# A change to a kernel

A Trainium2 kernel in raw Bass. Each change is traced through the code before it is run; then its result is given, and at the end why.

## The inputs

From the reference program:

~~~python
D_MODEL = 1024
BATCH = 1
SEQ = 256
DEPTH = 2
N_META = 16
D_ATTN = D_MODEL // 2
D_RNN = D_MODEL - D_ATTN
N_HEADS = 8
QK_NOPE = 64
QK_ROPE = 32
QK_HEAD = QK_NOPE + QK_ROPE
V_HEAD = D_ATTN // N_HEADS
Q_LORA = 384
KV_LORA = 256
ROPE_BASE = 10000.0
N_RNN_BLOCKS = 8
RNN_BLOCK = D_RNN // N_RNN_BLOCKS
CONV_W = 4
LRU_C = 8.0
D_FF = 2816
N_EXPERTS = 8
TOP_K = 2
D_FF_EXPERT = 1408
Q_BLOCK = 128
EPS = 1e-6
N_DENSE = (DEPTH + 1) // 2
N_MOE = DEPTH // 2
SPLITS = (Q_LORA, Q_LORA + KV_LORA, Q_LORA + KV_LORA + QK_ROPE, Q_LORA + KV_LORA + QK_ROPE + D_RNN)
D_IN = Q_LORA + KV_LORA + QK_ROPE + 2 * D_RNN
kernel_name = "hymba_mla_rglru_moe_trunk"
~~~

The reference program's inputs, by name, type and shape:

~~~text
x: float32 [1, 256, 1024]
positions: int32 [1, 256]
meta_tokens: float32 [16, 1024]
norm_mix_g: float32 [2, 1024]
w_in: float32 [2, 1024, 1696]
q_norm_g: float32 [2, 384]
w_uq: float32 [2, 384, 768]
kv_norm_g: float32 [2, 256]
w_ukv: float32 [2, 256, 1024]
q_head_g: float32 [2, 96]
k_head_g: float32 [2, 96]
conv_w: float32 [2, 4, 512]
conv_b: float32 [2, 512]
w_a: float32 [2, 8, 64, 64]
b_a: float32 [2, 512]
w_i: float32 [2, 8, 64, 64]
b_i: float32 [2, 512]
lru_lambda: float32 [2, 512]
attn_out_g: float32 [2, 512]
rnn_out_g: float32 [2, 512]
w_out: float32 [2, 1024, 1024]
norm_ffn_g: float32 [2, 1024]
ffn_w_gate: float32 [1, 1024, 2816]
ffn_w_up: float32 [1, 1024, 2816]
ffn_w_down: float32 [1, 2816, 1024]
router_w: float32 [1, 1024, 8]
moe_w_gate: float32 [1, 8, 1024, 1408]
moe_w_up: float32 [1, 8, 1024, 1408]
moe_w_down: float32 [1, 8, 1408, 1024]
~~~

## The kernel

This version passes the check below. Parts that the changes do not touch are left out, as marked.

~~~python
import concourse.bass as bass
from concourse import mybir
from concourse.alu_op_type import AluOpType as ALU
from contextlib import ExitStack, contextmanager
import numpy as np
F32 = mybir.dt.float32
F32R = mybir.dt.float32r
I32 = mybir.dt.int32
U32 = mybir.dt.uint32
ACT = mybir.ActivationFunctionType
AX = mybir.AxisListType
P = 128
D = 1024
KD = D // P
SEQ, NMETA = 256, 16
T = SEQ + NMETA
DEPTH = 2
DH2 = D // 2
CH = DH2 // P
NH, NOPE, ROPE = 8, 64, 32
# ... lines 21 to 27 left out
FC = FF // P
# ... lines 29 to 31 left out
TILES = [(0, NMETA), (NMETA, P), (NMETA + P, P)]
# ... lines 33 to 78 left out
def tiles(l):
    return (0, 1, 2) if l < DEPTH - 1 else (1, 2)
# ... lines 81 to 83 left out
    def __init__(self, bank, order, before, per_order=0, per_before=0):
        self.bank, self.order, self.before = bank, order, before
# ... lines 86 to 92 left out
        self.order, self.before, self.blocks, self.turn = 0, [0] * 8, {}, 0
    def add(self, name, bank=None):
        if bank is None:
            bank, self.turn = self.turn % 4, self.turn + 1
        self.blocks[name] = Block(bank, self.order, self.before[bank])
        self.order += 1
        self.before[bank] += 1
# ... lines 100 to 109 left out
    def link(self, ins):
        ins.then_inc(self.sem, 1)
        self.n += 1
        self.eng.wait_ge(self.sem, self.base + self.n)
# ... lines 114 to 124 left out
W_IN_COLS = [(0, QL), (QL, KVL + ROPE), (XR0, GC), (XR0 + GC, GC), (XR0 + DH2, GC), (XR0 + DH2 + GC, GC)]
CHUNK_OF_IN = [0, 1, 2, 3, 6, 7]
UQ, UKV, WO = 4, 5, 8
W_IN_PIECES = [(0, m * P, P) for m in range(QC)] + [(1, 0, P), (1, P, P), (1, KVL + ROPE - QKH, QKH)]
W_IN_PIECES += [(j, m * P, P) for j in range(2, 6) for m in range(2)]
# ... lines 130 to 139 stand in the diff
FF0, FFS0 = PER_MIX, MIX_SPLIT
MOE0, MOES0 = MIX0[1] + PER_MIX, SPLIT0[1] + MIX_SPLIT
def plan_blocks():
# ... lines 143 to 148 left out
    for l in range(DEPTH):
        def add(*name, bank=None):
            pl.add((l, *name), bank)
        for k, (n, c) in enumerate(IN_BLOCKS[:N_IN - CH]):
# ... lines 153 to 174 left out
        add("qkss", bank=4)
        add("gt", 0, bank=5)
# ... lines 177 to 196 stand in the diff
                pl.add(("ut", 0, 0), 4)
                pl.add(("ut", 1, 0), 6)
        if l == 0:
            for j, b in enumerate((0, 1, 2, 3)):
# ... lines 201 to 220 left out
META = NH
def items(t):
    return (META,) if t == 0 else tuple(range(NH + 1))
# ... lines 224 to 229 left out
for _l in range(DEPTH):
    for _name in [("att", _t) for _t in tiles(_l)] + ["n2"] * _l:
# ... lines 232 to 237 left out
MIXHI = [0, CH * (len(tiles(0)) + 1)]
def build(nc, ins, out):
    pl = plan_blocks()
    B = pl.blocks
    x, positions, meta = ins["x"], ins["positions"], ins["meta_tokens"]
    with ExitStack() as ctx:
        def sem(name):
            return ctx.enter_context(nc.semaphore(name))
        def sb(name, shape, dt=F32, to=ctx):
            return to.enter_context(nc.sbuf_tensor(name, shape, dt))
# ... lines 248 to 252 left out
        vrow = sb("vrow", [P, P])
        vec = sb("vec", [P, P])
# ... lines 255 to 261 stand in the diff
        ulo = sb("ulo", [P, KD, T], F32R)
        one = sb("one", [P, 1])
# ... lines 264 to 267 left out
        rv = sb("rv", [P, 5])
# ... lines 269 to 275 left out
        rr = sb("rr", [P, T])
        rsb = sb("rsb", [P, T])
        nsp4 = sb("nsp4", [P, DEPTH * CH])
        scr = sb("scr", [P, 32])
# ... lines 280 to 282 left out
        gt = sb("gt", [P, CH, T], to=mixer)
        xc = sb("xc", [P, CH, T], to=mixer)
        ta = sb("ta", [P, CH, T], to=mixer)
# ... lines 286 to 290 left out
        other = ExitStack()
# ... lines 292 to 303 left out
        other = ExitStack()
# ... lines 305 to 368 left out
        squares = sem("squares")
# ... lines 370 to 386 left out
        b_done = sem("b_done")
        gt_done = sem("gt_done")
        gsq_done = sem("gsq_done")
        ginner = sem("ginner")
        gtanh = sem("gtanh")
        rnn_done = sem("rnn_done")
# ... lines 393 to 397 left out
        rn_root = sem("rn_root")
        rn_done = sem("rn_done")
        qscale_done = sem("qscale_done")
        sc_done = sem("sc_done")
# ... lines 402 to 446 left out
        def fill(eng, b, i=0):
            if b.before or b.per_before:
                if isinstance(b.emptied(i), int) and b.emptied(i) == 0:
                    return
                eng.wait_ge(emptied[b.bank], b.emptied(i))
        def bank(b, rows=slice(0, P), cols=slice(0, T)):
            return ps[rows, b.bank, cols]
        FFB = B["ff0", 0].order
        def piece_used(s):
            for l in range(DEPTH):
# ... lines 457 to 459 left out
                if N_IN <= j < MIX_SPLIT:
                    return B[l, "wo", j - N_IN].ready()
# ... lines 462 to 467 left out
        def mix_piece(l, j):
            if j < N_IN:
# ... lines 470 to 472 left out
            n, m = divmod(j - N_IN, 2)
# ... lines 474 to 483 left out
                return MOE0 + n, piece_of(MOE0 + n, 4, w, 0, w)[:, 2 * m:2 * m + 2, :]
            return MOE0 + n, piece_of(MOE0 + n, 2 if n == 11 else 3, D, m * 512, 512)
# ... lines 486 to 492 stand in the diff
            return rnh[:, kk - CH, rows], rnl[:, kk - CH, rows]
        def matmul3(pe, dst, w, xs, start, stop, swap=False):
# ... lines 495 to 505 left out
        def _(sp):
            def freed(n, need_lo=None, need_filled=None):
                if need_lo is not None:
                    sp.wait_ge(lo_done, need_lo)
                if need_filled is not None:
# ... lines 511 to 575 left out
            def expert_loads(done):
                with sp.Fori(0, NE) as e:
                    for j in range(PER_EXPERT):
# ... lines 579 to 585 left out
                        else:
                            k0, k = ((0, 3), (3, 3), (6, 3), (9, 2))[j - 8]
# ... lines 588 to 602 left out
        def _(pool):
# ... lines 604 to 637 left out
            def power(ap):
                n[0] += 1
                pool.wait_ge(var_done, n[0])
                pool.tensor_tensor(ap, ap, mhalf[0:ap.shape[0], :].to_broadcast(list(ap.shape)), ALU.pow)\
                    .then_inc(rstd_done, 1)
# ... lines 643 to 660 left out
            for l in range(DEPTH):
                pool.wait_ge(lat_done, 5 * l + 5)
                many = ckv[:, :, 0:NMETA].rearrange("p k (o n) -> p k o n", o=1).to_broadcast([P, KVC, NH, NMETA])
# ... lines 664 to 666 left out
                pool.wait_ge(emptied[b.bank], b.before + 1)
                own = con[:, C_OWN:C_OWN + NH].rearrange("p (h o) -> p h o", o=1).to_broadcast([P, NH, VH])
# ... lines 669 to 682 stand in the diff
                        pool.tensor_tensor(qT[:, 0, NMETA:T], qT[:, 0, NMETA:T], qT[:, m, NMETA:T], ALU.add)\
                            .then_inc(nsum_done, 1)
                        pool.wait_ge(nsum_done, m)
                    power(rv[:, 3:5])
        @block.scalar
# ... lines 688 to 696 stand in the diff
            act.dma_start(xin[0:NMETA, 0, :], meta).then_inc(x_in[0], 16)
            act.wait_ge(zeroed, 1)
            for name, (first, per) in ROWS.items():
# ... lines 700 to 703 left out
                elif per > 1:
# ... lines 705 to 708 left out
            mark()
            def split(s, land, src, i=0, chunks=0):
# ... lines 711 to 716 left out
                elif s >= SPL:
                    act.wait_ge(filled, piece_used(s - SPL) + 2 * chunks * i)
                act.activation(placed(whi, s, src), src, ACT.Copy).then_inc(hi_done, 1)
            def mix(l, *js):
                for j in js:
                    split(SPLIT0[l] + j, *mix_piece(l, j))
# ... lines 723 to 727 left out
            def chunk(phase, c, c0, split_it=True):
                act.wait_ge(h_done, KD * phase + c + 1)
                l, g = divmod(phase, 2)
                if split_it:
                    act.activation(uhi[:, c, c0:T], hT[:, c, c0:T], ACT.Copy,
                                   scale=col(("norm_mix_g", "norm_ffn_g")[g], l, c)).then_inc(uhi_done, 1)
                dst = u32 if split_it else qT
                act.activation(dst[:, c, c0:T], hT[:, c, c0:T], ACT.Square).then_inc(nsq_done, 1)
            def root_all(b, dst, n, done):
                act.wait_ge(filled, b.ready())
                act.activation(dst, bank(b), ACT.Sqrt, bias=eps[:, :], scale=1.0 / n).then_inc(emptied[b.bank], 1)
                act.wait_ge(emptied[b.bank], b.before + 1)
                mark().then_inc(done, 1)
            def root_rows(b, rows):
# ... lines 742 to 745 left out
                mark().then_inc(rows_root, 1)
            def first_high(c):
                act.wait_ge(h_done, c + 1)
                act.activation(uhi[:, c, :], hT[:, c, :], ACT.Copy, scale=col("norm_mix_g", 0, c)).then_inc(uhi_done, 1)
            def first_squares(cs):
                for c in cs:
                    act.activation(u32[:, c, :], hT[:, c, :], ACT.Square).then_inc(nsq_done, 1)
            def tables():
# ... lines 754 to 758 left out
                act.activation(spt[:, 1, :], spt[:, 0, :], ACT.Exp, scale=-1.0).then_inc(splus_e, 1)
# ... lines 760 to 768 left out
            for l in range(DEPTH):
# ... lines 770 to 776 left out
                for k, (name, c) in enumerate(IN_BLOCKS[:N_IN - CH]):
                    if (name, c) == ("xr", 1):
                        root_rows(B[l, "latss"], 2)
                    if name == "xr" and c == 0:
                        act.wait_ge(cq_raw, 6 * l + 6)
                        act.activation(u32[:, 0:QC, :], cq[:, :, :], ACT.Square).then_inc(squares, 1)
                        act.activation(u32[:, QC:QC + KVC, :], ckv[:, :, :], ACT.Square).then_inc(squares, 1)
                        act.activation(kr[NOPE:QKH, 2, :], kr[NOPE:QKH, 0, :], ACT.Square).then_inc(krsq_done, 1)
# ... lines 785 to 787 left out
                def queries(hs):
                    r = slice(0, QKH)
                    for h in hs:
# ... lines 791 to 793 left out
                        act.activation(u32[r, h, :], bank(b, r), ACT.Square).then_inc(emptied[b.bank], 1)
# ... lines 795 to 803 left out
                mark().then_inc(ti_done, 1)
                act.wait_ge(vec_done, 2)
                def decays():
# ... lines 807 to 810 left out
                    for c in range(CH):
                        n = l * CH + c
                        act.activation(ta[:, c, :], ta[:, c, :], ACT.Tanh, bias=sp4[:, n:n + 1], scale=sp4[:, n:n + 1])\
                           .then_inc(th_done, 1)
                queries(range(NH // 2, NH))
                for h in range(NH):
# ... lines 817 to 819 left out
                    act.activation(kT[r, h, :], bank(b, r), ACT.Copy)
                    act.activation(ksq[r, h, :], bank(b, r), ACT.Square).then_inc(emptied[b.bank], 1)
                mark().then_inc(ksq_done, 1)
                act.wait_ge(xc_done, CH * (l + 1))
                decays()
                for t in range(3):
                    take(B[l, "v", t], vt[:, t, :], cols=slice(0, DH2))
                act.wait_ge(s_done, l + 1)
                act.activation(ta[:, :, :], ta[:, :, :], ACT.Sqrt, scale=0.25).then_inc(root_done, 1)
# ... lines 829 to 831 left out
                for t in range(3):
                    n = TILES[t][1]
# ... lines 834 to 842 stand in the diff
                    act.activation(scores[t][0:n, h, 0:keys], scores[t][0:n, h, 0:keys], ACT.Exp,
                                   bias=small[0:n, t, 1, h:h + 1], accum_out=small[0:n, t, 2, h:h + 1]).then_inc(exp_done, 1)
                def turned(t, h):
                    b = B[l, "p", t, h]
                    act.wait_ge(filled, b.ready())
                    if h >= 2:
                        act.wait_ge(pv_done, SUMS0[l, t] + h - 1)
                    act.activation(pT[:, 1, 0:t * P], ps[:, b.bank, 0:t * P], ACT.Copy).then_inc(emptied[b.bank], 1)
                def out_high(t):
                    lead, n = TILES[t]
                    b = B[l, "ot", t]
                    act.wait_ge(filled, b.ready())
                    for c in range(CH):
                        act.activation(mx[:, 0, c, lead:lead + n], ps[:, b.bank, c * P:c * P + n], ACT.Copy,
                                       scale=col("attn_out_g", l, c)).then_inc(mixhi, 1)
                def rn_high():
# ... lines 859 to 889 stand in the diff
                        mix(l, N_IN + SPL + m)
                    if m >= SPL and l == 0:
                        ff(m - SPL)
                    chunk(2 * l + 1, m, c0, split_it=l == 0)
                if l == 0:
                    act.wait_ge(n2_filled, 1)
                    act.activation(rsb[:, :], ps[:, 4, 0:T], ACT.Sqrt, bias=eps[:, :], scale=1.0 / D).then_inc(n2_root, 1)
                    def tanh_gate(k):
                        act.wait_ge(gs_done, k)
                        act.activation(tff[:, :, :], gsf[:, :, :], ACT.Tanh, scale=0.5).then_inc(sgff, 1)
                    with act.Fori(0, 5) as i:
                        for g in range(2):
# ... lines 902 to 908 left out
                            act.activation(ahi[:, bass.ds(4 * i + 2 * g, 2), :], aff[:, :, :], ACT.Copy).then_inc(ahi_done, 1)
# ... lines 910 to 915 left out
                    act.activation(ahi[:, 20:22, :], aff[:, :, :], ACT.Copy).then_inc(ahi_done, 1)
# ... lines 917 to 927 left out
            act.activation(rr[0:NE, 0:SEQ], ps[0:NE, b.bank, 0:SEQ], ACT.Copy).then_inc(emptied[b.bank], 1)
            act.wait_ge(emptied[b.bank], b.before + 1)
            mark().then_inc(lgs_done, 1)
            w(0, 0, 0)
            for hf in range(2):
                for t in range(2):
                    act.wait_ge(filled, B["ut", t, hf].ready())
                    act.wait_ge(rstd_done, POWERS[1, "n2"])
                    act.activation(uhi[:, :, :].rearrange("p k t -> p (k t)")[:, t * D + hf * 512:t * D + hf * 512 + 512],
                                   ps[:, B["ut", t, hf].bank, :], ACT.Copy, scale=rv[:, t + 3:t + 4]).then_inc(tok_hi, 1)
            w(0, 0, 1, 2)
            def experts(p):
                e0 = NE * p
                base = [XB[b] * NE * p - 2 for b in range(2)]
                def tokens(low, i):
                    for b in range(4):
                        act.wait_ge(xg_full, 8 * PAIRS * p + 4 * low + b + 1 + 8 * i)
                        act.activation((xel if low else xeh)[:, 2 * b:2 * b + 2, :, :],
                                       ps[:, b, :].rearrange("p (k h n) -> p k h n", k=2, h=2), ACT.Copy).then_inc(xg_free, 1)
                def result(n_used):
                    act.wait_ge(w_used, n_used)
                    act.activation(yhi[:, :], ps[:, 4:6, :].rearrange("p b n -> p (b n)"), ACT.Copy).then_inc(yhi_done, 1)
                def expert(e, gathers, more, first=False):
                    n0 = [base[bk] + XB[bk] * e for bk in range(2)]
                    used = W0 + EP * (e + e0)
                    def sigmoid(hf, width):
                        act.wait_ge(w_used, used + 8 * hf + 4)
                        act.activation(sg[:, 0:2 * width].rearrange("p (b n) -> p b n", b=2), ps[:, 0:2, 0:width],
                                       ACT.Tanh, scale=0.5).then_inc(sg_done, 1)
                    def turned(k0, bks):
                        for bk, cnt, blk in bks:
                            act.wait_ge(xr_full[bk], n0[bk] + blk)
                            act.activation(heh[:, k0:k0 + cnt, :], ps[:, 6 + bk, 0:cnt * P].rearrange("p (k n) -> p k n", k=cnt),
                                           ACT.Copy).then_inc(xr_hi[bk], 1)
                            k0 += cnt
# ... lines 963 to 966 left out
                    if first and not p:
                        act.wait_ge(top_done, 1)
                        act.activation(rtmp[:, 1, 0:2], rtmp[:, 0, 0:2], ACT.Exp).then_inc(topx, 1)
# ... lines 970 to 1009 left out
        def _(dve):
# ... lines 1011 to 1026 left out
            def mix(l, *js):
                for j in js:
                    lo(SPLIT0[l] + j, *mix_piece(l, j))
            def ff(c, i=0, chunks=0):
                lo(FFS0 + c, *ff_piece(c), i, chunks)
            def rows(l, name, n):
                dve.wait_ge(rows_root, ROWS_DONE[l, name])
                dve.reciprocal(rr[0:n, :], rr[0:n, :]).then_inc(rows_done, 1)
# ... lines 1035 to 1039 left out
            def turned_in(c):
# ... lines 1041 to 1043 left out
                dve.engine_nop().then_inc(h_done, 1)
# ... lines 1045 to 1050 left out
            dve.engine_nop().then_inc(vec_done, 1)
# ... lines 1052 to 1058 left out
            for l in range(DEPTH):
# ... lines 1060 to 1065 left out
                def scaled(name, c):
                    b = B[l, name, c]
                    r = slice(NOPE, QKH) if name == "kr" else slice(0, P)
                    dst = {"q": cq[:, c % QC, :], "kv": ckv[:, c % KVC, :], "kr": kr[r, 0, :], "xr": xr[:, c, CONV - 1:],
                           "gt": gt[:, c, :]}[name]
                    dve.wait_ge(filled, b.ready())
                    dve.tensor_tensor(dst, bank(b, r), rsb[r, :], ALU.mult).then_inc(emptied[b.bank], 1)
                    dve.wait_ge(emptied[b.bank], b.before + 1)
                for k, (name, c) in enumerate(IN_BLOCKS[:N_IN - CH]):
# ... lines 1075 to 1077 left out
                    if name != "xr":
                        dve.engine_nop().then_inc(cq_raw, 1)
# ... lines 1080 to 1082 left out
                    if (name, c) == ("xr", 2):
                        for bc, lat, g, cs in (("cqbc", cq, "q_norm_g", QC), ("kvbc", ckv, "kv_norm_g", KVC)):
# ... lines 1085 to 1089 left out
                            dve.engine_nop().then_inc(emptied[b.bank], 1)
# ... lines 1091 to 1102 left out
                link(dve.scalar_tensor_tensor(tb[:, :, :], tb[:, :, :], 1.0, xc[:, :, :], ALU.add, ALU.mult))
# ... lines 1104 to 1121 left out
                link(dve.tensor_tensor(gt[:, :, :], decay, decay, ALU.mult))
                dve.scalar_tensor_tensor(ta[:, :, :], gt[:, :, :], 1.0, ta[:, :, :], ALU.add, ALU.mult).then_inc(s_done, 1)
                dve.wait_ge(root_done, l + 1)
                dve.tensor_tensor(tb[:, :, :], tb[:, :, :], ta[:, :, :], ALU.mult).then_inc(b_done, 1)
                dve.wait_ge(b_done, l + 1)
# ... lines 1127 to 1133 stand in the diff
                    if h == 0:
                        dve.wait_ge(ksq_done, l + 1)
# ... lines 1136 to 1144 stand in the diff
                    keys = lead + n
                    m0 = C_MASK + T - P - lead
                    for h in range(NH):
                        b = B[l, "s", t, h]
                        dve.wait_ge(filled, b.ready())
                        q = dve.tensor_tensor_reduce(out=scores[t][0:n, h, 0:keys], in0=ps[0:n, b.bank, 0:keys],
                                                     in1=con[0:n, m0:m0 + keys], scale=rt[0:n, t, h:h + 1],
                                                     scalar=-3e38, op0=ALU.add, op1=ALU.max,
                                                     accum_out=small[0:n, t, 0, h:h + 1])
                        q.then_inc(emptied[b.bank], 1)
                    dve.wait_ge(emptied[b.bank], b.before + 1)
                    dve.tensor_scalar(small[0:n, t, 1, :], small[0:n, t, 0, :], -1.0, None, ALU.mult).then_inc(sc_done, 1)
                def turned(t, h):
                    b = B[l, "p", t, h]
                    cols = t * P if h < META else TILES[t][1]
                    dve.wait_ge(filled, b.ready())
                    if t and h >= 2:
                        dve.wait_ge(pv_done, SUMS0[l, t] + h - 1)
                    dve.tensor_copy(pT[:, 0, 0:cols], ps[:, b.bank, 0:cols]).then_inc(emptied[b.bank], 1)
                def averages(t):
                    n = TILES[t][1]
                    o = osb[0:n, t % 2, :]
                    dve.wait_ge(exp_done, NH * (len(tiles(0)) * l + tiles(l).index(t) + 1))
                    link(dve.reciprocal(small[0:n, t, 3, :], small[0:n, t, 2, :]))
                    b = B[l, "o", t]
                    dve.wait_ge(filled, b.ready())
                    dve.tensor_tensor(o.rearrange("p (h d) -> p h d", h=NH), ps[0:n, b.bank, :].rearrange("p (h d) -> p h d", h=NH),
                                      small[0:n, t, 3, :].rearrange("p (h o) -> p h o", o=1).to_broadcast([n, NH, VH]), ALU.mult)\
                       .then_inc(emptied[b.bank], 1)
                    dve.wait_ge(emptied[b.bank], b.before + 1)
                    junk = kr[0:n, :, :].rearrange("p a t -> p (a t)")[:, 0:DH2]
                    link(dve.tensor_tensor_reduce(out=junk, in0=o, in1=o, scale=1.0, scalar=0.0, op0=ALU.mult, op1=ALU.add,
                                                  accum_out=small[0:n, t, 4, 1:2]))
                    dve.tensor_scalar(rv[0:n, t:t + 1], small[0:n, t, 4, 1:2], 1.0 / DH2, EPS, ALU.mult, ALU.add)\
                       .then_inc(var_done, 1)
                def normed(t):
                    n = TILES[t][1]
                    dve.wait_ge(rstd_done, POWERS[l, ("att", t)])
                    dve.tensor_scalar(osb[0:n, t % 2, :], osb[0:n, t % 2, :], rv[0:n, t:t + 1], None, ALU.mult)\
# ... lines 1184 to 1190 stand in the diff
                    lead, n = TILES[t]
                    b = B[l, "ot", t]
# ... lines 1193 to 1199 left out
                def rn_scaled(cs):
                    dve.wait_ge(rn_done, l + 1)
                    for c in cs:
                        dve.scalar_tensor_tensor(tb[:, c, c0:T], xc[:, c, c0:T], col("rnn_out_g", l, c),
                                                 rr[:, c0:T], ALU.mult, ALU.mult).then_inc(rg_done, 1)
                def rn_low():
                    for c in range(CH):
# ... lines 1207 to 1251 stand in the diff
                for m in range(KD):
                    b = B[l, "wo", m]
# ... lines 1254 to 1257 left out
                    dve.engine_nop().then_inc(h_done, 1)
                    if l:
                        dve.tensor_scalar(u32[:, m, c0:T], hT[:, m, c0:T], col("norm_ffn_g", l, m), None, ALU.mult)\
                           .then_inc(u_done, 1)
                    if m < SPL:
                        mix(l, N_IN + SPL + m)
                    elif l == 0:
# ... lines 1265 to 1267 left out
                if l == 0:
                    dve.wait_ge(n2_root, 1)
                    dve.reciprocal(rsb[:, :], rsb[:, :]).then_inc(rsb_done, 1)
                    def group(banks, k, gate_at, m, lows):
# ... lines 1272 to 1275 left out
                        dve.engine_nop().then_inc(gs_done, 1)
# ... lines 1277 to 1285 left out
                        dve.engine_nop().then_inc(aff_done, 1)
# ... lines 1287 to 1290 left out
                    dve.engine_nop().then_inc(alo_done, 1)
# ... lines 1292 to 1301 left out
                    for m in range(KD):
# ... lines 1303 to 1306 left out
                        dve.engine_nop().then_inc(emptied[b.bank], 1)
# ... lines 1308 to 1331 left out
            dve.tensor_scalar(rv[:, 3:5], ps[:, b.bank, 0:2], 1.0 / D, EPS, ALU.mult, ALU.add).then_inc(var_done, 1)
            dve.engine_nop().then_inc(emptied[b.bank], 1)
# ... lines 1334 to 1365 left out
            dve.engine_nop().then_inc(tok_lo, 1)
            dve.engine_nop().then_inc(hact_done, 1)
            dve.engine_nop().then_inc(gate_read, 1)
# ... lines 1369 to 1374 left out
            dve.tensor_tensor(rtmp[:, 0, 0:2], rtmp[:, 0, 0:2], rv[:, 3:5], ALU.mult).then_inc(top_done, 1)
            def shares():
# ... lines 1377 to 1389 left out
                for bk in range(2):
                    dve.engine_nop().then_inc(xr_free[bk], 1)
            def experts(p):
# ... lines 1393 to 1405 left out
                def expert(e, hot_next, more, first=False):
# ... lines 1407 to 1409 left out
                    def turned(k0, bks, k):
                        for bk, cnt, blk in bks:
                            dve.wait_ge(xr_hi[bk], hbase[bk] + k + XH[bk] * e)
                            dve.tensor_tensor(hel[:, k0:k0 + cnt, :], ps[:, 6 + bk, 0:cnt * P].rearrange("p (k n) -> p k n", k=cnt),
                                              heh[:, k0:k0 + cnt, :].bitcast(F32), ALU.subtract).then_inc(xr_free[bk], 1)
                            k0 += cnt
# ... lines 1416 to 1474 left out
            dve.engine_nop().then_inc(acc_done, 1)
        @block.tensor
        def _(pe):
# ... lines 1478 to 1508 left out
            def dense_block(b, s, ks, n, c0, x_of, row0=0, start=True, stop=True, wait_x=None):
                chunk_ready(s)
                for kk in ks:
                    if wait_x is not None:
# ... lines 1513 to 1521 left out
            for l in range(DEPTH):
                c0 = first_token(l)
                def w_in_block(k):
                    name, c = IN_BLOCKS[k]
                    b = B[l, name, c]
                    fill(pe, b)
                    dense_block(b, SPLIT0[l] + k, range(KD), W_IN_PIECES[k][2], 0, normed_in,
                                wait_x=2 * KD * l if k == 0 else None).then_inc(filled, 1)
                for k, (name, c) in enumerate(IN_BLOCKS[:N_IN - CH]):
                    w_in_block(k)
                    if k == 0:
                        b = B[l, "n1ss"]
                        fill(pe, b)
                        pe.wait_ge(nsq_done, 2 * KD * l + KD)
                        total(b.bank, u32, KD).then_inc(filled, 1)
# ... lines 1537 to 1543 stand in the diff
                        pe.wait_ge(rows_done, ROWS_DONE[l, "lat"])
                        for row, bc in enumerate(("cqbc", "kvbc")):
                            b = B[l, bc]
                            fill(pe, b)
                            spread(b.bank, row, 2).then_inc(filled, 1)
                def queries(hs):
# ... lines 1550 to 1553 left out
                    for h in hs:
                        b = B[l, "uq", h]
                        fill(pe, b)
# ... lines 1557 to 1562 left out
                for kind, name in enumerate(("wa", "wi")):
                    for c in range(CH):
                        b = B[l, name, c]
                        fill(pe, b)
                        pe.wait_ge(xc_done, CH * l + c + 1)
                        pe.matmul(bank(b), gdiag[:, kind, c, :], xc[:, c, :], start=True, stop=True).then_inc(filled, 1)
# ... lines 1569 to 1605 left out
                fill(pe, b)
# ... lines 1607 to 1611 left out
                def source(c):
                    return u32[:, c, :] if c < NH else ksq[:, c - NH, :] if c < 2 * NH else kr[:, 2, :]
                sums(b.bank, source, parts).then_inc(filled, 1)
                w_in_block(N_IN - CH)
                pe.wait_ge(rows_done, ROWS_DONE[l, "qk"])
                b = B[l, "qrt"]
                fill(pe, b)
                for t, (lead, n) in enumerate(TILES):
                    q = pe.transpose(ps[0:n, b.bank, NH * t:NH * t + NH], rr[0:NH, lead:lead + n], ident[0:NH, 0:NH])
                q.then_inc(filled, 1)
                for h in range(NH):
# ... lines 1623 to 1630 stand in the diff
                    for h in range(NH):
                        b = B[l, "s", t, h]
                        fill(pe, b)
                        kb = B[l, "kbc", h]
# ... lines 1635 to 1647 stand in the diff
                            fill(pe, b)
                            if h == META:
                                pe.wait_ge(pm_done, turn + 1)
                                q = pe.transpose(ps[:, b.bank, 0:n], pm[0:n, t % 2, :], ident[0:n, 0:n])
                            else:
                                pe.wait_ge(exp_done, NH * turn + h + 1)
                                for j in range(t):
                                    kl = NMETA + j * P
                                    q = pe.transpose(ps[:, b.bank, j * P:(j + 1) * P], scores[t][0:n, h, kl:kl + P], ident)
                            q.then_inc(filled, 1)
                        if i:
                            g = its[i - 1]
                            b = B[l, "p", t, g]
                            pe.wait_ge(emptied[b.bank], b.before + 1)
                            if g == META:
                                pe.wait_ge(v0_done, l + 1)
                                pe.matmul(ps[0:n, o, :], pT[:, 0, 0:n], vt[:, 0, :], start=(t == 0), stop=True,
                                          skip_group_check=True).then_inc(filled, 1)
                            else:
                                for j in range(t):
                                    q = pe.matmul(ps[0:n, o, g * VH:(g + 1) * VH], pT[:, g % 2, j * P:(j + 1) * P],
                                                  vt[:, j + 1, g * VH:(g + 1) * VH], start=(g == 0 and j == 0), stop=False,
                                                  skip_group_check=True)
                                q.then_inc(pv_done, 1)
                def out_turned(t):
                    n = TILES[t][1]
                    b = B[l, "ot", t]
                    fill(pe, b)
                    pe.wait_ge(on_done, len(tiles(0)) * l + tiles(l).index(t) + 1)
                    for c in range(CH):
                        q = pe.transpose(ps[:, b.bank, c * P:c * P + n], osb[0:n, t % 2, c * P:(c + 1) * P], ident[0:n, 0:n])
                    q.then_inc(filled, 1)
# ... lines 1680 to 1693 stand in the diff
                    b = B["lgT"]
                    if c == 0:
                        fill(pe, b)
                        pe.wait_ge(rw_in, 16)
                    pe.wait_ge(u_done, c + 1)
                    q = pe.matmul(ps[0:NE, b.bank, 0:SEQ], rw[:, c, :], u32[:, c, NMETA:T], start=(c == 0), stop=(c == KD - 1))
                    if c == KD - 1:
                        q.then_inc(filled, 1)
                    for t in range(2):
                        b = B["ut", t, c // 4]
                        lead, n = TILES[t + 1]
                        if c % 4 == 0:
                            fill(pe, b)
                        q = pe.transpose(ps[:, b.bank, c % 4 * P:c % 4 * P + P], u32[:, c, lead:lead + n], ident)
                        if c % 4 == 3:
                            q.then_inc(filled, 1)
                pe.wait_ge(rnlo, l + 1)
                for m in halves:
# ... lines 1712 to 1718 stand in the diff
                    if m not in halves:
                        fill(pe, b)
                    dense_block(b, SPLIT0[l] + N_IN + m, range(CH) if m in halves else range(KD), P, c0, mix_in,
# ... lines 1722 to 1724 left out
                if l == 1:
                    b = B[l, "n2ss"]
                    fill(pe, b)
                    pe.matmul(ps[0:1, b.bank, 511:512], one[:, :], one[:, :], start=True, stop=True).then_inc(w_used, W0)
# ... lines 1729 to 1732 left out
                    for t in range(2):
                        lead, n = TILES[t + 1]
                        for c in (0, KD - 1):
                            q = pe.matmul(ps[:, b.bank, t:t + 1], qT[:, c, lead:lead + n], one[:, :], start=(c == 0),
# ... lines 1737 to 1739 left out
                    fill(pe, b)
# ... lines 1741 to 1744 left out
                else:
                    def group(banks, s, per, i, emp):
                        for m in range(4):
# ... lines 1748 to 1757 left out
                            if not per and m == 0:
                                pe.wait_ge(emptied[4], B["ff", 0].before)
                                pe.wait_ge(nsq_done, 2 * KD)
                                total(4, u32, KD).then_inc(n2_filled, 1)
# ... lines 1762 to 1766 left out
                    def down(m, hf):
                        b = B["dn", m % 4]
                        k0 = hf * FC // 2
# ... lines 1770 to 1953 left out
~~~

## The check

Each version is built for the chip and then run in the instruction-level simulator with its race detector on. The run must end, and the outputs must be finite and agree with the reference within bounds. A version can fail by a data race, a semaphore race, a deadlock, NaN or inf, wrong values, a read of memory that it has not written, or a refusal by the build. The simulator fills memory that was never written with NaN and refuses most reads of bytes that still belong to an earlier tile.

## Change 1, to the kernel above

~~~diff
--- before.py
+++ after.py
@@ -130,10 +130,11 @@
 IN_BLOCKS = [("q", c) for c in range(QC)] + [("kv", 0), ("kv", 1), ("kr", 0)]
 IN_BLOCKS += [("xr", c) for c in range(CH)] + [("gt", c) for c in range(CH)]
 N_IN = len(W_IN_PIECES)
-ATTENTION = [[("scores", 0), ("scores", 1), ("values", 0), ("scores", 2), ("out", 0), ("values", 1), ("rnss", None),
-              ("out", 1), ("values", 2), ("out", 2)],
-             [("scores", 1), ("scores", 2), ("values", 1), ("rnss", None), ("out", 1), ("values", 2),
-              ("out", 2)]]
+ATTENTION = [[("scores", 0), ("scores", 1), ("gt", 1), ("meta", 0), ("gt", 2), ("values", 0), ("gt", 3), ("scores", 2),
+              ("values", 1), ("out", 0), ("rnss", None), ("values", 2), ("out", 1), ("out", 2)],
+             [("scores", 1), ("gt", 1), ("gt", 2), ("gt", 3), ("scores", 2), ("values", 1), ("rnss", None),
+              ("values", 2), ("out", 1), ("out", 2)]]
+GT_BANK = (5, 7, 4, 7)
 N_FF = 2 * (FF // GC) + KD
 MIX0 = [0, PER_MIX + N_FF]
 SPLIT0 = [0, MIX_SPLIT + 2 * N_FF]
@@ -177,20 +178,23 @@
         add("qrt", bank=4)
         for h in range(NH):
             add("kbc", h)
-        for c in range(1, CH):
-            add("gt", c, bank=(5, 6, 7, 5)[c])
         for what, t in ATTENTION[l]:
             if what == "scores":
                 for h in range(NH):
                     add("s", t, h)
+            elif what == "gt":
+                add("gt", t, bank=GT_BANK[t])
+            elif what == "meta":
+                add("p", t, META, bank=6)
             elif what == "values":
-                for h in items(t):
-                    add("p", t, h, bank=6 + h % 2)
+                if t:
+                    for h in items(t):
+                        add("p", t, h, bank=6 + h % 2)
                 add("o", t, bank=5)
             elif what == "out":
                 add("ot", t, bank=4)
             else:
-                add(what, bank=4)
+                add(what)
         for m in range(KD):
             add("wo", m, bank=None if l == 0 else m % 3)
             if l and m == 4:
@@ -255,7 +259,6 @@
         hT = sb("hT", [P, KD, T])
         u32 = sb("u32", [P, KD, T])
         other = ExitStack()
-        score1 = sb("score1", [P, NH, T], to=other)
         score2 = sb("score2", [P, NH, T], to=other)
         other.close()
         uhi = sb("uhi", [P, KD, T], F32R)
@@ -486,7 +489,7 @@
         def placed(ring, s, src):
             k, n = src.shape[1], src.shape[2]
             return ring[:, s % SPL, 0:k * n].rearrange("p (k c) -> p k c", k=k)
-        scores = [u32, score1, score2]
+        scores = [u32, u32[:, :, NMETA:], score2]
         def mix_in(kk, rows):
             if kk < CH:
                 return mx[:, 0, kk, rows], mx[:, 1, kk, rows]
@@ -669,14 +672,23 @@
                 v0 = vt[:, 0, :].rearrange("p (h d) -> p h d", h=NH)
                 pool.tensor_tensor(v0, v0, own, ALU.mult).then_inc(v0_done, 1)
                 pool.wait_ge(v0_done, l + 1)
-                for t in tiles(l):
+                def metas(t):
                     m = TILES[t][1]
                     turn = len(tiles(0)) * l + tiles(l).index(t)
                     pool.wait_ge(exp_done, NH * (turn + 1))
                     pool.tensor_copy(pm[0:m, t % 2, :].rearrange("p (h n) -> p h n", h=NH), scores[t][0:m, :, 0:NMETA])\
                         .then_inc(pm_done, 1)
                     pool.wait_ge(pm_done, turn + 1)
-                    power(rv[0:m, t:t + 1])
+                def average_power(t):
+                    power(rv[0:TILES[t][1], t:t + 1])
+                if l == 0:
+                    metas(0)
+                metas(1)
+                if l == 0:
+                    average_power(0)
+                metas(2)
+                average_power(1)
+                average_power(2)
                 if l:
                     for m in range(1, KD - 1):
                         pool.wait_ge(nsq_done, 3 * KD + m + 1)
@@ -688,9 +700,9 @@
         def _(act):
             chain = Chain(act, a_link)
             marks = [0]
-            def mark():
+            def mark(func=ACT.Copy):
                 marks[0] += 1
-                return act.activation(scr[:, marks[0] - 1:marks[0]], one[:, :], ACT.Copy)
+                return act.activation(scr[:, marks[0] - 1:marks[0]], one[:, :], func)
             def settle():
                 chain.link(mark())
             act.dma_start(con[:, C_ID:C_ID + P], ins["constants"][:, C_ID:C_ID + P]).then_inc(id_in, 16)
@@ -834,9 +846,16 @@
                     q = act.activation(rt[0:n, t, :], ps[0:n, b.bank, NH * t:NH * t + NH], ACT.Copy, scale=QKH ** -0.5)
                 q.then_inc(emptied[b.bank], 1)
                 mark().then_inc(qscale_done, 1)
-                act.wait_ge(gt_done, l + 1)
-                act.wait_ge(b_done, l + 1)
-                act.activation(ta[:, :, :], gt[:, :, :], ACT.Square).then_inc(gsq_done, 1)
+                mark(ACT.Exp)
+                def gate_square(c):
+                    act.wait_ge(gt_done, CH * l + c + 1)
+                    act.activation(ta[:, c, :], gt[:, c, :], ACT.Square).then_inc(gsq_done, 1)
+                def gate_tanh(c):
+                    act.wait_ge(ginner, CH * l + c + 1)
+                    act.activation(ta[:, c, :], ta[:, c, :], ACT.Tanh, scale=0.7978845608028654).then_inc(gtanh, 1)
+                def rnn_square(c):
+                    act.wait_ge(rnn_done, CH * l + c + 1)
+                    act.activation(ta[:, c, :], xc[:, c, :], ACT.Square).then_inc(squares, 1)
                 def exponential(t, h):
                     lead, n = TILES[t]
                     keys = lead + n
@@ -859,31 +878,44 @@
                     for c in range(CH):
                         act.wait_ge(rg_done, CH * l + c + 1)
                         act.activation(rnh[:, c, c0:T], tb[:, c, c0:T], ACT.Copy).then_inc(mixhi, 1)
-                tl = tiles(l)
-                for k0, t in enumerate(tl):
-                    act.wait_ge(sc_done, len(tiles(0)) * l + k0 + 1)
+                def exponentials(t, after=None):
+                    act.wait_ge(sc_done, len(tiles(0)) * l + tiles(l).index(t) + 1)
                     for h in range(NH):
                         exponential(t, h)
-                        if k0 and h % 2:
-                            if tl[k0 - 1]:
-                                turned(tl[k0 - 1], h)
-                    if k0 == 0:
-                        act.wait_ge(ginner, l + 1)
-                        act.activation(ta[:, :, :], ta[:, :, :], ACT.Tanh, scale=0.7978845608028654).then_inc(gtanh, 1)
-                    elif k0 == 1:
-                        act.wait_ge(rnn_done, l + 1)
-                        act.activation(ta[:, :, :], xc[:, :, :], ACT.Square).then_inc(squares, 1)
-                    if t == 2 and l == 0:
-                        out_high(0)
-                    if t == 2:
-                        root_all(B[l, "rnss"], rr[:, :], DH2, rn_root)
-                t = tl[-1]
-                out_high(1)
+                        if after is not None:
+                            after(h)
+                def between(h):
+                    if h % 2:
+                        turned(1, h)
+                    if h == 3:
+                        gate_tanh(3)
+                mix(l, N_IN)
+                act.wait_ge(b_done, l + 1)
+                gate_square(0)
+                if l == 0:
+                    exponentials(0)
+                exponentials(1)
+                gate_square(1)
+                gate_tanh(0)
+                mix(l, N_IN + 1)
+                gate_square(2)
+                gate_tanh(1)
+                mix(l, N_IN + 2)
+                gate_square(3)
+                gate_tanh(2)
+                for c in range(CH - 1):
+                    rnn_square(c)
+                exponentials(2, between)
+                rnn_square(3)
+                mix(l, N_IN + 3)
+                if l == 0:
+                    out_high(0)
+                root_all(B[l, "rnss"], rr[:, :], DH2, rn_root)
                 for h in range(1, NH, 2):
-                    turned(t, h)
-                    mix(l, N_IN + h // 2)
+                    turned(2, h)
                     if h == 3:
                         rn_high()
+                out_high(1)
                 out_high(2)
                 for m in range(KD):
                     if m < SPL:
@@ -1127,7 +1159,10 @@
                 rows(l, "qk", 2 * NH)
                 for c in range(CH):
                     q = dve.tensor_tensor_scan(xc[:, c, :], decay[:, c, :], tb[:, c, :], 0.0, ALU.mult, ALU.add)
-                scaled("gt", 0)
+                def gelu_gate(c):
+                    scaled("gt", c)
+                    dve.engine_nop().then_inc(gt_done, 1)
+                gelu_gate(0)
                 for h in range(NH):
                     b = B[l, "kbc", h]
                     dve.wait_ge(filled, b.ready())
@@ -1136,9 +1171,6 @@
                     n = slice(0, NOPE)
                     dve.scalar_tensor_tensor(kT[n, h, :], kT[n, h, :], col("k_head_g", l, 0, n), bank(b, n), ALU.mult, ALU.mult)
                     dve.tensor_tensor(kT[r, h, :], kr[r, 1, :], bank(b, r), ALU.mult).then_inc(emptied[b.bank], 1)
-                for c in range(1, CH):
-                    scaled("gt", c)
-                dve.engine_nop().then_inc(gt_done, 1)
                 dve.wait_ge(qscale_done, l + 1)
                 def maxima(t):
                     lead, n = TILES[t]
@@ -1184,7 +1216,7 @@
                        .then_inc(on_done, 1)
                 high = {}
                 at = MIXHI[l]
-                for what in [t for t in tiles(l) if t < 2] + ["rn", 2]:
+                for what in [t for t in tiles(l) if t < 1] + ["rn", 1, 2]:
                     at += CH
                     high[what] = at
                 def out_low(t):
@@ -1207,45 +1239,60 @@
                         dve.wait_ge(mixhi, high["rn"] - CH + c + 1)
                         q = dve.tensor_tensor(rnl[:, c, c0:T], tb[:, c, c0:T], rnh[:, c, c0:T].bitcast(F32), ALU.subtract)
                     q.then_inc(rnlo, 1)
-                def gelu_inner():
-                    dve.wait_ge(gsq_done, l + 1)
-                    link(dve.tensor_scalar(ta[:, :, :], ta[:, :, :], 0.044715, 1.0, ALU.mult, ALU.add))
-                    dve.tensor_tensor(ta[:, :, :], ta[:, :, :], gt[:, :, :], ALU.mult).then_inc(ginner, 1)
-                def gelu_times():
-                    dve.wait_ge(gtanh, l + 1)
-                    link(dve.scalar_tensor_tensor(ta[:, :, :], ta[:, :, :], 1.0, gt[:, :, :], ALU.add, ALU.mult))
-                    dve.scalar_tensor_tensor(xc[:, :, :], ta[:, :, :], 0.5, xc[:, :, :], ALU.mult, ALU.mult).then_inc(rnn_done, 1)
-                tl = tiles(l)
-                maxima(tl[0])
-                maxima(tl[1])
-                gelu_inner()
+                def gelu_inner(c):
+                    dve.wait_ge(gsq_done, CH * l + c + 1)
+                    link(dve.tensor_scalar(ta[:, c, :], ta[:, c, :], 0.044715, 1.0, ALU.mult, ALU.add))
+                    dve.tensor_tensor(ta[:, c, :], ta[:, c, :], gt[:, c, :], ALU.mult).then_inc(ginner, 1)
+                def gelu_times(c):
+                    dve.wait_ge(gtanh, CH * l + c + 1)
+                    link(dve.scalar_tensor_tensor(ta[:, c, :], ta[:, c, :], 1.0, gt[:, c, :], ALU.add, ALU.mult))
+                    dve.scalar_tensor_tensor(xc[:, c, :], ta[:, c, :], 0.5, xc[:, c, :], ALU.mult, ALU.mult).then_inc(rnn_done, 1)
+                if l == 0:
+                    maxima(0)
+                maxima(1)
+                gelu_inner(0)
+                mix(l, N_IN)
+                gelu_gate(1)
+                gelu_times(0)
                 if l == 0:
                     turned(0, META)
+                gelu_inner(1)
+                gelu_gate(2)
+                gelu_times(1)
+                gelu_inner(2)
+                gelu_gate(3)
+                gelu_times(2)
+                maxima(2)
+                gelu_inner(3)
+                turned(1, 0)
+                if l == 0:
                     averages(0)
-                    gelu_times()
-                    maxima(2)
+                turned(1, 2)
+                gelu_times(3)
+                turned(1, 4)
+                if l == 0:
                     normed(0)
-                for h in range(0, NH, 2):
-                    turned(1, h)
-                    if l and h == 2:
-                        gelu_times()
+                turned(1, 6)
+                mix(l, N_IN + 1)
                 turned(1, META)
+                averages(1)
                 if l == 0:
                     out_low(0)
-                averages(1)
+                mix(l, N_IN + 2)
+                turned(2, 0)
                 dve.wait_ge(rn_root, l + 1)
                 dve.reciprocal(rr[:, :], rr[:, :]).then_inc(rn_done, 1)
+                turned(2, 2)
+                rn_scaled((0, 1))
                 normed(1)
+                turned(2, 4)
+                rn_scaled((2, 3))
+                turned(2, 6)
+                rn_low()
+                turned(2, META)
+                mix(l, N_IN + 3)
+                averages(2)
                 out_low(1)
-                for h in range(0, NH, 2):
-                    turned(2, h)
-                    mix(l, N_IN + h // 2)
-                    if h < 4:
-                        rn_scaled((h, h + 1))
-                    if h == 4:
-                        rn_low()
-                turned(2, META)
-                averages(2)
                 normed(2)
                 out_low(2)
                 dve.engine_nop().then_inc(mixlo, 1)
@@ -1537,7 +1584,7 @@
                     if (name, c) == ("xr", 0):
                         b = B[l, "latss"]
                         fill(pe, b)
-                        pe.wait_ge(squares, 3 * l + 2)
+                        pe.wait_ge(squares, (2 + CH) * l + 2)
                         parts = [(c, slice(0, P), (C_LATQ if c < QC else C_LATK, 2)) for c in range(QC + KVC)]
                         sums(b.bank, lambda c: u32[:, c, :], parts).then_inc(filled, 1)
                     if (name, c) == ("xr", 2):
@@ -1623,8 +1670,6 @@
                     b = B[l, "kbc", h]
                     fill(pe, b)
                     spread(b.bank, NH + h, 2 * NH, QKH).then_inc(filled, 1)
-                for k in range(N_IN - CH + 1, N_IN):
-                    w_in_block(k)
                 pe.wait_ge(qrot_done, l + 1)
                 def score(t):
                     lead, n = TILES[t]
@@ -1635,13 +1680,14 @@
                         pe.wait_ge(emptied[kb.bank], kb.before + 1)
                         pe.matmul(ps[0:n, b.bank, 0:lead + n], qT[0:QKH, h, lead:lead + n], kT[0:QKH, h, 0:lead + n],
                                   start=True, stop=True).then_inc(filled, 1)
-                def values(t):
+                def values(t, p_too=True, o_too=True):
                     lead, n = TILES[t]
                     turn = len(tiles(0)) * l + tiles(l).index(t)
                     o = B[l, "o", t].bank
                     its = items(t)
-                    fill(pe, B[l, "o", t])
-                    for i in range(len(its) + 1):
+                    if o_too:
+                        fill(pe, B[l, "o", t])
+                    for i in range(0 if p_too else 1, len(its) + (1 if o_too else 0)):
                         if i < len(its):
                             h = its[i]
                             b = B[l, "p", t, h]
@@ -1680,14 +1726,18 @@
                 for what, t in ATTENTION[l][:-1]:
                     if what == "scores":
                         score(t)
+                    elif what == "gt":
+                        w_in_block(N_IN - CH + t)
+                    elif what == "meta":
+                        values(t, o_too=False)
                     elif what == "values":
-                        values(t)
+                        values(t, p_too=t > 0)
                     elif what == "out":
                         out_turned(t)
                     elif what == "rnss":
                         b = B[l, "rnss"]
                         fill(pe, b)
-                        pe.wait_ge(squares, 3 * (l + 1))
+                        pe.wait_ge(squares, (2 + CH) * (l + 1))
                         total(b.bank, ta, CH).then_inc(filled, 1)
                 halves = range(4 if l == 0 else 3)
                 def chosen(c):
@@ -1712,7 +1762,8 @@
                     b = B[l, "wo", m]
                     fill(pe, b)
                     dense_block(b, SPLIT0[l] + N_IN + m, range(CH, KD), P, c0, mix_in, stop=False)
-                out_turned(2)
+                    if m == 2:
+                        out_turned(2)
                 pe.wait_ge(mixlo, l + 1)
                 for m in range(KD):
                     b = B[l, "wo", m]
~~~

### Trace

1. The diff, hunk by hunk.
- `ATTENTION` is reordered, adds "gt" and "meta" items, and `GT_BANK = (5, 7, 4, 7)` is new.
- `plan_blocks`: gt1 to bank 7, gt2 to bank 4, gt3 to bank 7. p(0,META) goes to bank 6 by itself, o(0) later, and rnss takes a rotating bank of 0..3.
- `score1` is gone. `scores[1]` is `u32[:, :, NMETA:]`.
- Pool: `metas` and `average_power` are separated and reordered.
- ACT: `mark(func)`. The gate work on `ta` becomes per chunk (`gsq_done`, `ginner`, `gtanh`, `rnn_done`, `squares`), and the mix, exponential, turned and out order changes.
- DVE: `gelu_gate(c)` with `gt_done` per chunk, `gelu_inner(c)`, `gelu_times(c)`, a new order for turned, averages, normed and mix, and a new `high` list.
- PE: `squares` thresholds, gt blocks moved into the attention list, `values` with `p_too` and `o_too`, and `out_turned(2)` inside the wo loop.

2. Does PE fill blocks in plan order, as `filled` counts? Layer 0 plan: s(0,*), s(1,*), gt1, p(0,META), gt2, o(0), gt3, s(2,*), p(1,*), o(1), ot0, rnss, p(2,*), o(2), ot1, ot2. PE walks the same list. `values(0, o_too=False)` runs `range(0, 1)`: one transpose, `filled` +1, and `if i` is false. `values(0, p_too=False)` runs `range(1, 2)`: only the META matmul, +1. ot2 is issued at m == 2 of the first halves, and those halves carry no increment (`stop=False` with no then_inc shown). The order matches.

3. Do the two score views in `u32` collide? t=0 writes columns 0..15 of rows 0..15. t=1 writes absolute columns 16..159 (keys = 144). The PE slice is `kl` = 16..143 of the view, absolute 32..159. They are disjoint. The earlier reader of u32 is the qkss sum, issued on PE before the scores, and the skill page on TensorE says matmuls complete in program order. DVE writes only after `filled` of s(0,0). The later writers of u32 follow `h_done`, hence wo, hence all transposes and `pm_done`. Closed.

4. `score2` is now the first allocation of `other`, so after `other.close()` it overlies `uhi` instead of `ulo`. Does gt3, which reads uhi through `normed_in`, finish before `maxima(2)` writes? gt3 stands ahead of ("scores", 2) in both lists, and DVE waits `filled` of s(2,0). That order closes it in both layers.

5. Semaphore arithmetic. `squares` per layer: two latent increments and CH = 4 from `rnn_square`, 6 in total. latss waits 6l+2 and rnss waits 6(l+1). `gt_done`, `gsq_done`, `ginner`, `gtanh` and `rnn_done` give 4 per layer and are waited at CH*l+c+1. The mixhi order on ACT in layer 0 is out_high(0), rn_high, out_high(1), out_high(2), and `high` is [0, "rn", 1, 2]. Consistent.

6. Bank use. Bank 7: gt1, gt3, then p(1,1), each behind `fill`. Bank 4: qrt, gt2, ot0, ot1, ot2. Bank 5: gt0, o(0), o(1), o(2). The bank 5 chain needs its emptiers traced, because DVE was reordered.

7. Joint trace of layer 0, first part. DVE: gelu_gate(0), the kbc reads, maxima(0), maxima(1). ACT: gate_square(0) has gt_done 1 and b_done 1, then exponentials(0) and (1). DVE: gelu_inner(0) with gsq_done 1, mix, then gelu_gate(1) takes gt1, which PE issues after the scores of t=1. ACT: gate_square(1) with gt_done 2, gate_tanh(0) with ginner 1. DVE: gelu_times(0) with gtanh 1. No cycle here.

8. Middle part. DVE `turned(0, META)` waits for p(0,META). Pool `metas(0)` has exp_done 8, PE transposes, DVE empties bank 6. gelu_inner(1), then gelu_gate(2) with gt2 in bank 4 after qrt is emptied. gelu_times(1) needs gtanh 2: ACT mix, gate_square(2) with gt_done 3, gate_tanh(1) with ginner 2. PE values(0): `fill` for o(0) needs only gt0 emptied, then the META matmul with p(0,META) emptied. PE gt3 in bank 7 after gt1. DVE gelu_inner(2), gelu_gate(3), gelu_times(2) and maxima(2) all proceed, and gelu_inner(3) has gsq_done 4.

9. Next part: who empties o(0) before o(1)? The DVE lines now read:
`gelu_inner(3)` / `turned(1, 0)` / `if l == 0:` / `averages(0)`.
`turned(1, 0)` waits `dve.wait_ge(filled, b.ready())` for p(1,0). PE issues that transpose inside `values(1)`, whose first action is `if o_too:` / `fill(pe, B[l, "o", t])`. For o(1) this is `wait_ge(emptied[5], before)`. The plan's bank 5 blocks before o(1) in layer 0 include gt0 and o(0), because `add` raises `before[bank]` for each. So the wait needs the increment of o(0). Its only source is the tensor_tensor in `averages(0)` with `.then_inc(emptied[b.bank], 1)`, on DVE after `turned(1, 0)`.

10. Could something else break this? `filled` is one counter raised only as PE fills blocks. PE stands at the fill of o(1), so p(1,0), next in order after s(2,7), is never counted. `emptied[5]` has only the gt0 increment from `scaled` (plus any from blocks before gt0, which `before` counts too). No other engine reads o(0). Since `fill` precedes the item loop, even the first transpose is held, so the new pT slots do not help. Before the change, `averages(0)` ran ahead of every `turned(1, h)`. PE waits on DVE and DVE waits on PE, in every schedule: a cycle.

11. Remaining places, briefly. In layer 1 there is no o(0): o(1) needs only gt0 emptied, and then turned(1,*) and averages(1) precede turned(2,0), so that layer has no such cycle. In layer 0 averages(1) also stands before `turned(2, 0)`, so o(2) would be fine. ACT `between` waits for p(1,1), behind the same stall. The extra `mark` adds one `scr` column per layer. The full count of marks lies in omitted lines and is not judged. `mark(ACT.Exp)` writes finite e into its own column.

12. Weighing. No race was found among the accesses ahead of the stall. The riskiest, `score2` over `uhi`, is ordered by gt3 before the t=2 scores. The cycle at bank 5 in layer 0 (PE at the fill of o(1), DVE at `turned(1, 0)`) is certain and met in the first layer. The forecast is a deadlock.

Verdict before the run: it deadlocks (chance of passing: 3 in 100).

### Result

The version deadlocked.

~~~text
DeadlockException: Deadlock detected!
simulate(): machine quiescent with 14 timeline(s) still parked — deadlock:
  Core 0: PE waits for ACT, ACT waits for PE.
  The program has branches, so an instruction said to be still to come may never run.
  Core 0: PE is stuck at I-6223 (EventSemaphore, just before kernel.py:1702): emptied5 (Sem113) is 2 and must be >= 3. ACT I-1414 (Activation, kernel.py:739) would add 1, but comes 378 instructions after I-804, where ACT is stuck; 11 more instructions would add to it.
  Core 0: ACT is stuck at I-804 (Activation, kernel.py:869): filled (Sem107) is 99 and must be >= 101. PE I-6224 (Matmult, kernel.py:1702) would add 1, but comes 1 instruction after I-6223, where PE is stuck; 174 more instructions would add to it.
  Core 0: SP is stuck at I-84 (DMACopy, kernel.py:563): lo_done (Sem105) is 15 and must be >= 16. DVE I-3294 (TensorTensor,
~~~

## Trying a fix

Step 9 found it: PE I-6223 is the fill of `o(1)`, with `emptied5` at 2 of 3, and the missing increment sits in `averages(0)` behind `turned(1, 0)`. ACT's 101 is likely `p(1,1)`. The repair here runs `averages(0)` first; PE's fill stays.

~~~diff
--- before.py
+++ after.py
@@ -1265,7 +1265,7 @@
                 maxima(2)
                 gelu_inner(3)
-                turned(1, 0)
                 if l == 0:
                     averages(0)
+                turned(1, 0)
                 turned(1, 2)
                 gelu_times(3)
~~~

`averages(0)` needs only `o(0)`, which PE fills before `gt3`, and the t=0 exponentials. It then empties bank 5, so PE reaches `p(1,0)`. Traced on, both layers' turned, `gate_tanh(3)`, `rn_high` and `out_turned(2)` waits close without a cycle, and `lo_done` 16 comes from `mix(l, N_IN + 1)`. The remaining risk is a race or slot count in left-out lines that the stall hid; a pass is the likelier outcome. Chance of passing: 83 in 100.

The patched version passed the check.

The run confirms that the cycle is gone and that both layers finish with no race reported; it was not run on a chip. The patch cures the fault: it swaps two DVE calls and adds no wait. It gives up only the place of `turned(1, 0)` ahead of `averages(0)`. Another place to mend is `values`, where the fill of o could stand just before the first matmul into it; that form was not run. That lo_done 16 comes from `mix(l, N_IN + 1)` rests partly on left-out lines.

## Why change 1 failed

The rule comes from the code: `fill` waits until every earlier block of the same bank has been emptied, and for t = 1 and 2 `values(t)` calls it for o(t) before its first transpose. So o(0) has to be emptied before DVE waits for anything that `values(1)` fills. The passing kernel kept to this by running `averages(0)` before any `turned(1, h)`. These are real semaphore waits in the engines' own instruction streams, so a chip would hang as well.

The trace in hindsight. Step 9 decided it, by asking who empties o(0) before o(1) is filled; step 10 showed that nothing else could release PE. The printed part of the message pairs PE with ACT, because it names an ACT instruction far ahead as one that would add to `emptied5`; it breaks off before any line on where DVE is stuck. DVE's place at `turned(1, 0)` is read from the code, and the swap that passed bears it out. A remark in step 10 is false: it speaks of "the new pT slots", but the diff does not change `pT`, whose two slots were there before; the argument does not rest on it. Step 10 also allowed for "any from blocks before gt0" in bank 5; the message's target of 3 before o(1) shows one such block, which lies in left-out lines. The failing run stopped in layer 0 and did not test layer 1 or the later steps. The patched version keeps the score views, the chunked gate and the semaphore counts, and it passed. The number of marks in `scr` rested on left-out lines.

To carry over. When a change moves the emptying of one PSUM block behind a wait for a later block's fill, list that bank's blocks in order and check that the filling engine does not wait for that same emptying before it reaches the later fill.
